# A change to a kernel

A Trainium2 kernel in raw Bass. Each change is traced through the code before it is run; then its result is given, and at the end why.

## The inputs

From the reference program:

~~~python
D_MODEL = 2048
BATCH = 1
SEQ = 256
DEPTH = 1
MEM_LEN = 256
HEAD_DIM = 64
RWKV_WIDTH = D_MODEL // 2
RWKV_HEADS = RWKV_WIDTH // HEAD_DIM
DECAY_LORA = max(32, int(round(1.8 * RWKV_WIDTH ** 0.5 / 32)) * 32)
AAA_LORA = max(32, int(round(1.8 * RWKV_WIDTH ** 0.5 / 32)) * 32)
GATE_LORA = max(32, int(round(0.6 * RWKV_WIDTH ** 0.8 / 32)) * 32)
GN_EPS = 64e-5
SWA_WIDTH = D_MODEL - RWKV_WIDTH
SWA_Q_HEADS = SWA_WIDTH // HEAD_DIM
SWA_KV_HEADS = max(1, SWA_Q_HEADS // 8)
SWA_GROUP = SWA_Q_HEADS // SWA_KV_HEADS
WINDOW = 128
BLOCK = 128
ROPE_THETA = 10000.0
SHIFT_COLS = 3 * RWKV_WIDTH + DECAY_LORA + AAA_LORA + GATE_LORA
SWA_COLS = SWA_WIDTH + 2 * SWA_KV_HEADS * HEAD_DIM
IN_COLS = SHIFT_COLS + SWA_COLS
XATTN_HEADS = 4
XATTN_HEAD_DIM = D_MODEL // XATTN_HEADS
D_FF = ((8 * D_MODEL // 3 + 255) // 256) * 256
RMS_EPS = 1e-6
NEG_INF = -1e30
kernel_name = 'hymba_rwkv7_swa_sink_macaron_layer'
~~~

The reference program's inputs, by name, type and shape:

~~~text
x: float32 [1, 256, 2048]
mem: float32 [1, 256, 2048]
f1_norm: float32 [1, 2048]
f1_gate: float32 [1, 2048, 5632]
f1_up: float32 [1, 2048, 5632]
f1_down: float32 [1, 5632, 2048]
mix_norm: float32 [1, 2048]
w_in: float32 [1, 2048, 4640]
b_in_attn: float32 [1, 1280]
rw_mu: float32 [1, 3360]
rw_w0: float32 [1, 1024]
rw_decay_up: float32 [1, 64, 1024]
rw_a0: float32 [1, 1024]
rw_aaa_up: float32 [1, 64, 1024]
rw_gate_up: float32 [1, 160, 1024]
rw_k_k: float32 [1, 1024]
rw_k_a: float32 [1, 1024]
rw_r_k: float32 [1, 16, 64]
rw_lnx_w: float32 [1, 1024]
rw_lnx_b: float32 [1, 1024]
attn_sinks: float32 [1, 16]
w_out: float32 [1, 2048, 2048]
b_out: float32 [1, 2048]
xa_norm: float32 [1, 2048]
mem_norm: float32 [1, 2048]
w_xq: float32 [1, 2048, 2048]
w_xkv: float32 [1, 2048, 4096]
w_xo: float32 [1, 2048, 2048]
f2_norm: float32 [1, 2048]
f2_gate: float32 [1, 2048, 5632]
f2_up: float32 [1, 2048, 5632]
f2_down: float32 [1, 5632, 2048]
final_norm: float32 [2048]
~~~

## The kernel

This version passes the check below. Parts that the changes do not touch are left out, as marked.

~~~python
from contextlib import ExitStack
import numpy as np
import concourse.bass as bass
from concourse import mybir
F32 = mybir.dt.float32
F32R = mybir.dt.float32r
ALU = mybir.AluOpType
ACT = mybir.ActivationFunctionType
AX_X = mybir.AxisListType.X
P = 128
D = 2048
T = 256
KT = D // P
# ... lines 14 to 18 left out
C = 1024
UN = C // P
# ... lines 21 to 25 left out
L = 64
# ... lines 27 to 29 left out
COLS = 2 * P
# ... lines 31 to 34 left out
STEPS = D_FF // COLS
# ... lines 36 to 105 left out
    def before(self, b, i=0, nb=0):
# ... lines 107 to 121 left out
def build(nc, A, out):
    W, B = Weights(), Blocks()
    full = [True] * 4
    V_UP1, B_UP1 = W.add(full, 2 * STEPS), B.add([0, 1], STEPS)
# ... lines 126 to 136 left out
    V_DOWN2, B_DOWN2 = W.add([True] * 11 + [False], 8), B.add([1, 0], 4)
    X1, MIX, MEM, XA, F2, FINAL = range(6)
    FILL_X, FILL_MIX, FILL_MEM, FILL_XA, FILL_F2 = range(5)
    ctx = ExitStack()
    with ctx:
# ... lines 142 to 144 left out
        def S(name):
            if name not in sems:
                sems[name] = ctx.enter_context(nc.semaphore(name))
            return sems[name]
        def need(eng, i, *names):
            for n in names:
                eng.wait_ge(S(n), i + 1)
# ... lines 152 to 160 left out
        sq = sb("sq", [P, 2, T])
        sqacc = sb("sqacc", [P, T])
        ones = sb("ones", [P, P])
        ident = sb("unit", [P, P])
        ms = sb("ms", [P, T])
        rstd = sb("rstd", [P, T])
        small = sb("small", [P, 152])
# ... lines 168 to 171 left out
        M = sb("M", [P, M_WORDS])
# ... lines 173 to 231 left out
        Yi = xview(1024, UN, P)
        gup = M[:, X0[0]:X0[0] + 2 * C].rearrange("p (a b) -> p a b", b=C)
# ... lines 234 to 238 left out
        Sc = view(512, UN, L)
# ... lines 240 to 244 left out
        KX = view(KT * T, KT, T)
        VX = view(2 * D, 2, D)
# ... lines 247 to 253 left out
        mid = ctx.enter_context(nc.psum_tensor("mid", [P, 4, 512], F32))
        bank = [mid[:, n, :] for n in range(4)]
        b8 = [bk.rearrange("p (u t) -> p u t", t=L) for bk in bank]
        b4 = [bk.rearrange("p (u t) -> p u t", t=P) for bk in bank]
        b2 = [bk.rearrange("p (u t) -> p u t", t=T) for bk in bank]
        two = [mid[:, 2 * n:2 * n + 2, :].rearrange("p b (u t) -> p (b u) t", t=P) for n in range(2)]
        dram_x = nc.dram_tensor("spill_x", (D, T), F32, kind="Internal").ap().rearrange("(t p) n -> p t n", p=P)
        dram_k = nc.dram_tensor("spill_k", (D, T), F32, kind="Internal").ap().rearrange("(t p) n -> p t n", p=P)
        dram_v = nc.dram_tensor("spill_v", (T, D), F32, kind="Internal").ap().rearrange("(t p) n -> p t n", p=P)
# ... lines 263 to 275 left out
        def pc(name, k=0):
            a = PCOL[name] + k
            return par[:, bass.ds(a, 1)] if not isinstance(a, int) else par[:, a:a + 1]
        def plain(eng):
            eng.sem_inc(S("passed"), 1)
        def per_unit(name):
            return par[:, PCOL[name]:PCOL[name] + UN].unsqueeze(2).to_broadcast([P, UN, L])
# ... lines 283 to 290 left out
        def load(sp, v, src, i=0, per=0):
            s, n = v % RING, W.uses(v, i, per)
            if W.count(v) > 1:
                sp.wait_ge(low_ready[s], n - 1)
                if not isinstance(i, int):
                    plain(sp)
            sp.dma_start(raw[:, s, :].rearrange("p (t n) -> p t n", n=src.shape[2]), src).then_inc(raw_landed[s], 16)
        def split_high(act, v, i=0, per=0):
            if W.missing(v):
                return
            s, n = v % RING, W.uses(v, i, per)
            act.wait_ge(raw_landed[s], 16 * n)
            if W.count(v) > 1:
                act.wait_ge(parts_used[s], n - 1)
            act.activation(parts[:, s, :, 0, :], raw[:, s, :].rearrange("p (t n) -> p t n", n=COLS), ACT.Copy)\
               .then_inc(high_ready[s], 1)
        def split_low(dve, v, i=0, per=0):
# ... lines 308 to 311 left out
            dve.tensor_tensor(parts[:, s, :, 1, :], raw[:, s, :].rearrange("p (t n) -> p t n", n=COLS),
                              parts[:, s, :, 0, :].bitcast(F32), ALU.subtract).then_inc(low_ready[s], 1)
        def ahead(split, eng, v, chunks, i=0, per=0):
            for j in range(chunks):
                split(eng, v + j + LEAD, i, per)
# ... lines 317 to 345 left out
        def copy_low(act, b, v_last, i=0, per=0):
            p = B.pair[b]
            act.wait_ge(parts_used[v_last % RING], W.uses(v_last, i, per))
            act.activation(low[:, p, :, :], acc[p][:, :, 1, :], ACT.Copy).then_inc(low_copied, 1)
        def add_low(dve, b, i=0, nb=0):
            p = B.pair[b]
            dve.wait_ge(low_copied, b + 1 + i * nb)
            dve.tensor_tensor(total[:, :, :], acc[p][:, :, 0, :], low[:, p, :, :], ALU.add).then_inc(bank_free[p], 1)
            dve.wait_ge(bank_free[p], 2 + B.before(b, i, nb))
        rb = rstd[:, :].unsqueeze(1).to_broadcast([P, 2, T])
        def fill_act(act, norm, gain, blk, src, fill):
            for e in range(2):
# ... lines 358 to 364 stand in the diff
            plain(act)
            act.activation(sq[:, :, :], src[:, bass.ds(2 * blk, 2), :], ACT.Square).then_inc(S("sq_ready"), 1)
        def fill_dve(dve, gain, blk, src, fill):
            dve.wait_ge(S("xs_high"), 8 * fill + blk + 1)
            for e in range(2):
                k = 2 * blk + e
                m = dve.scalar_tensor_tensor(xs[:, bass.ds(k, 1), 1, :], src[:, bass.ds(k, 1), :], pc(gain, k),
                                             xs[:, bass.ds(k, 1), 0, :].bitcast(F32), ALU.mult, ALU.subtract)
            m.then_inc(S("xs_ready"), 1)
        def filled(fill):
# ... lines 375 to 392 stand in the diff
                for e in range(2):
                    pe.matmul(to[:, 256 + e:257 + e], sqacc[:, e * P:(e + 1) * P], ones[:, 0:1],
                              start=True, stop=True)
            pe.matmul(to[:, 0:T], ones[:, :], sqacc[:, :], start=True, stop=True).then_inc(S("ms_ready"), 1)
        def norm_act(act, norm):
            act.wait_ge(S("ms_eps"), norm + 1)
            if norm == MEM:
                act.activation(small[:, 146:148], small[:, 144:146], ACT.Sqrt)
            act.activation(ms[:, :], ms[:, :], ACT.Sqrt).then_inc(S("root_ready"), 1)
        def norm_dve(dve, norm):
            dve.wait_ge(S("ms_ready"), norm + 1)
            to = bank[2 if norm == MEM else 0]
            if norm == MEM:
                dve.tensor_scalar(small[:, 144:146], to[:, 256:258], RMS_EPS, None, ALU.add)
            dve.tensor_scalar(ms[:, :], to[:, 0:T], RMS_EPS, None, ALU.add).then_inc(S("ms_eps"), 1)
            dve.wait_ge(S("root_ready"), norm + 1)
            if norm == MEM:
                dve.reciprocal(rcol[:, :], small[:, 146:148])
            dve.reciprocal(rstd[:, :], ms[:, :]).then_inc(S("dve_step"), 1)
# ... lines 412 to 415 left out
        def ffn_act(act, ffn, b0, v0, vend):
# ... lines 417 to 421 left out
            def up_part(b, v, step, i=0):
# ... lines 423 to 425 left out
                plain(act)
                act.activation(hs[:, bass.ds(step * 2, 2), 0, :], total[:, :, :], ACT.Copy)\
                   .then_inc(S("hidden_high"), 1)
            gate_part(b0, v0)
            with act.Fori(0, STEPS - 1) as i:
                ahead(split_high, act, v0 + 4, 4, i, 8)
                up_part(b0 + 1, v0 + 4, i, i)
                ahead(split_high, act, v0 + 8, 4, i, 8)
                gate_part(b0 + 2, v0 + 8, i)
            ahead(split_high, act, vend - 4, 4)
            up_part(b0 + 2 * STEPS - 1, vend - 4, STEPS - 1)
        def ffn_dve(dve, ffn, b0, v0, vend):
# ... lines 438 to 440 left out
            def up_part(b, step, i=0):
# ... lines 442 to 451 left out
                dve.tensor_tensor(hs[:, bass.ds(step * 2, 2), 1, :], total[:, :, :],
                                  hs[:, bass.ds(step * 2, 2), 0, :].bitcast(F32), ALU.subtract)\
                   .then_inc(S("hidden_split"), 1)
            gate_part(b0)
            with dve.Fori(0, STEPS - 1) as i:
                own.rounds(i, 2)
                ahead(split_low, dve, v0 + 4, 4, i, 8)
                up_part(b0 + 1, i, i)
                ahead(split_low, dve, v0 + 8, 4, i, 8)
                gate_part(b0 + 2, i)
            own.end(STEPS - 1)
            ahead(split_low, dve, vend - 4, 4)
            up_part(b0 + 2 * STEPS - 1, STEPS - 1)
        def ffn_pe(pe, ffn, b0, v0, vend, norm, fill):
            products(pe, b0, v0, 4, xs, filled(fill))
            norm_pe(pe, norm)
            with pe.Fori(0, STEPS - 1) as i:
# ... lines 469 to 475 left out
        def resid_act(act, res, b, v_last, blk, norm, gain, fill, i=0, per=0):
            copy_low(act, b, v_last, i, per)
            act.wait_ge(S("x_updated"), 8 * res + blk + 1)
            plain(act)
            if fill is None:
# ... lines 481 to 486 stand in the diff
            add_low(dve, b, i, nb)
            xx = x[:, bass.ds(2 * blk, 2), :]
            if bias:
                for e in range(2):
                    xe = x[:, bass.ds(2 * blk + e, 1), :]
                    m = dve.scalar_tensor_tensor(xe, total[:, e:e + 1, :], pc(bias, 2 * blk + e), xe, ALU.add, ALU.add)
            else:
                m = dve.scalar_tensor_tensor(xx, total[:, :, :], half, xx, ALU.mult, ALU.add)
            m.then_inc(S("x_updated"), 1)
            dve.wait_ge(S("x_updated"), 8 * res + blk + 1)
            if fill is not None:
                fill_dve(dve, gain, blk, x, fill)
        @block.sync
        def _(sp):
            def cols(name):
                return A[name].rearrange("(t p) n -> p t n", p=P)
            def piece(w, j, c0):
                return w[:, KC * j:KC * (j + 1), c0:c0 + COLS] if isinstance(c0, int) else \
                    w[:, KC * j:KC * (j + 1), bass.ds(c0, COLS)]
            def ffn(v_up, v_down, pre):
                wg, wu, wd = cols(pre + "_gate"), cols(pre + "_up"), cols(pre + "_down")
                for j in range(8):
                    load(sp, v_up + j, piece((wg, wu)[j // 4], j % 4, 0))
                with sp.Fori(0, STEPS - 1) as i:
                    for j in range(8):
                        load(sp, v_up + 8 + j, piece((wg, wu)[j // 4], j % 4, i * COLS + COLS), i, 8)
                with sp.Fori(0, 8) as i:
                    for j in range(11):
                        load(sp, v_down + j, piece(wd, j, i * COLS), i, 12)
            def square(v, name, c0=0, order=(0, 1, 2, 3)):
                w = cols(name)
                with sp.Fori(0, 8) as i:
                    for j in range(4):
                        load(sp, v + j, piece(w, order[j], i * COLS + c0), i, 4)
            ffn(V_UP1, V_DOWN1, "f1")
            win = cols("w_in")
            for b in range(4):
                for j in range(4):
# ... lines 525 to 531 stand in the diff
                load(sp, V_LORA + j, piece(win, j, LORA_COL))
            for j in range(2):
                load(sp, V_TAIL + j, win[:, 8 * j:8 * j + 8, TAIL_COL:TAIL_COL + P])
            with sp.Fori(0, 12) as i:
                for j in range(4):
                    load(sp, V_RKV + j, piece(win, j, i * COLS), i, 4)
            wkv = cols("w_xkv")
            for j in range(4):
                load(sp, V_MEM + j, piece(wkv, j, 0))
            with sp.Fori(0, TC - 1) as c:
                for m in range(1, 5):
                    for j in range(4):
                        load(sp, V_MEM + 4 * m + j, piece(wkv, j, mem_block(m, c)[1] * COLS), c, 16)
            for m in range(1, 4):
                for j in range(4):
                    load(sp, V_MEM + 4 * m + j, piece(wkv, j, mem_block(m, TC - 1)[1] * COLS), TC - 1, 16)
            square(V_OUT, "w_out", 0, (2, 3, 0, 1))
# ... lines 549 to 556 stand in the diff
        def _(pool):
            pool.memset(small[:, 140:141], 0.0).then_inc(bank_free[0], 1)
            pool.memset(small[:, 141:142], 0.0).then_inc(bank_free[1], 1)
            pool.memset(small[:, 142:143], 0.0).then_inc(S("sq_added"), 1)
            pool.memset(ones[:, :], 1.0 / D).then_inc(S("ones_ready"), 1)
            sum_squares(pool, X1)
            sum_squares(pool, MIX)
# ... lines 564 to 572 stand in the diff
            pool.dma_start(daw[0:64, :], A["rw_decay_up"]).then_inc(S("rw_tables"), 16)
            pool.dma_start(daw[64:128, :], A["rw_aaa_up"]).then_inc(S("rw_tables"), 16)
            pool.wait_ge(S("swa_done"), 4)
            pool.dma_start(dram_q, q_all).then_inc(S("y_spilled"), 16)
            for m in (Bh, Kh, Abd, AakT, Pm):
                pool.memset(m, 0.0).then_inc(S("rw_cleared"), 1)
            for p in range(2):
# ... lines 580 to 590 stand in the diff
                    .then_inc(S("X_pairs"), 1)
                need(pool, c, "X_pairs")
                pool.tensor_tensor(Xi, Xi, ident[:, :].unsqueeze(1).to_broadcast([P, UN, P]), ALU.add)
                for n in range(5):
                    if n:
                        pool.wait_ge(S("P_done"), c * 5 + n)
                    a = rwc["level"][0] + n * P
                    pool.tensor_tensor(Am, Araw, rwt[:, a:a + P].unsqueeze(1).to_broadcast([P, UN, P]), ALU.mult)\
                        .then_inc(S("Am"), 1)
            with pool.Fori(0, TC - 1) as c:
                masks(c)
# ... lines 602 to 608 stand in the diff
            pool.dma_start(x[:, 0:8, :], dram_x[:, 0:8, :]).then_inc(S("x_back"), 16)
            need(pool, 3, "gate_done")
            pool.dma_start(x[:, 8:16, :], dram_x[:, 8:16, :]).then_inc(S("x_back"), 16)
# ... lines 612 to 622 stand in the diff
            if kind == "pe":
                chunk_products(eng, b, v - j % 4, j % 4, 4, xs, None, i, 8, 2)
            elif kind == "act":
                split_high(eng, v + LEAD, i, 8)
                if j % 4 == 3:
                    copy_low(eng, b, v, i, 8)
            else:
                split_low(eng, v + LEAD, i, 8)
                if j % 4 == 3:
                    add_low(eng, b, i, 2)
                    shift_in(eng)
                    for e in range(2):
                        k = i * 4 + 2 * n + e
                        m = eng.scalar_tensor_tensor(rkv[:, bass.ds(k, 1), :], up[:, e:e + 1, :], pc("mu", k),
# ... lines 637 to 644 left out
        def mem_chunk(eng, kind, c, m, j, tiles=range(KC)):
# ... lines 646 to 650 left out
            elif kind == "act":
                split_high(eng, v + j + LEAD, c, 16)
                if j == 3:
                    copy_low(eng, b, v + 3, c, 16)
            else:
                split_low(eng, v + j + LEAD, c, 16)
                if j == 3:
                    add_low(eng, b, c, 4)
                    eng.wait_ge(kv_spilled[odd_one], c * 32 + 16 * (m // 2 + 1))
                    by = rcol[:, :].unsqueeze(2).to_broadcast([P, 2, T]) if by_token else rb
                    eng.tensor_tensor((gate, up)[odd_one][:, :, :], total[:, :, :], by, ALU.mult)\
                       .then_inc(S("kv_out"), 1)
        def mem_store(act, c, m):
            by_token, col = mem_block(m, c)
            act.wait_ge(S("kv_out"), c * 4 + m + 1)
            if by_token:
                dst = dram_v[:, :, bass.ds((col - 8) * COLS, COLS)]
            else:
                dst = dram_k[:, bass.ds(col * 2, 2), :]
            act.dma_start(dst, (gate, up)[m % 2][:, :, :]).then_inc(kv_spilled[m % 2], 16)
        XSCALE = float(D // 4) ** -0.5
        xmax, xneg, xsum, xrec = (small[:, 112 + 4 * n:116 + 4 * n] for n in range(4))
        mx, negm, es, sums, rden = (small[:, 72 + 8 * n:80 + 8 * n] for n in range(5))
        def halves(eng, dst, src, name, mask=None, scale=None):
            for h in range(2):
                rows, co = slice(h * HD, h * HD + HD), slice(h * L, h * L + L)
                if mask is not None:
                    m = eng.tensor_tensor(dst[rows, :, co], src[rows, :, :],
                                          mask[rows, :].unsqueeze(1).to_broadcast([HD, UN, L]), ALU.mult)
                elif scale is not None:
                    m = eng.tensor_tensor(dst[rows, :, co], src[rows, :, :], scale[rows, :, :], ALU.mult)
                elif eng is nc.scalar:
                    m = eng.activation(dst[rows, :, co], src[rows, :, :], ACT.Copy)
                else:
                    m = eng.tensor_copy(dst[rows, :, co], src[rows, :, :])
            if name:
                m.then_inc(S(name), 1)
        def bcast(table):
            return table.unsqueeze(1).to_broadcast([P, UN, L])
        def odd(m, b, e):
            return m.rearrange("p (n two b) -> p n two b", two=2, b=b)[:, :, e, :]
# ... lines 692 to 708 stand in the diff
                for u in range(2):
                    ahead(split_high, act, V_DOWN1 + 12 * u, 12, i, 24)
                    resid_act(act, 0, B_DOWN1 + u, V_DOWN1 + 12 * u + 10, 2 * i + u, MIX, "mix_norm", FILL_MIX, i, 24)
            ahead(split_high, act, V_Q, 4)
            norm_act(act, MIX)
            copy_low(act, B_Q, V_Q + 3)
            for b in range(1, 4):
                ahead(split_high, act, V_Q + 4 * b, 4)
                copy_low(act, B_Q + b, V_Q + 4 * b + 3)
            ahead(split_high, act, V_KV, 4)
            copy_low(act, B_KV, V_KV + 3)
            ahead(split_high, act, V_LORA, 4)
            copy_low(act, B_LORA, V_LORA + 3)
            need(act, 0, "v_turned", "vpad_cleared")
            for g in range(2):
                vp = vpad[:, g, :].rearrange("p (b e n) -> p b e n", b=2, e=2)
                for e in range(2):
                    m = act.activation(vp[:, :, e, e * HD:(e + 1) * HD],
                                       bank[1].rearrange("p (b n) -> p b n", n=P)[:, 0:2, g * HD:(g + 1) * HD],
                                       ACT.Copy)
            m.then_inc(S("vpad_ready"), 1)
            need(act, 0, "k_selected")
            act.activation(kpad, mid[:, 2:4, :].rearrange("p b (u t) -> p (b u) t", t=T), ACT.Copy)\
               .then_inc(S("kpad_ready"), 1)
            ahead(split_high, act, V_TAIL, 4)
            copy_low(act, B_TAIL, V_TAIL + 1)
# ... lines 735 to 741 stand in the diff
                square(act, MEM, i * 2, x)
                rkv_chunk(act, "act", i, 2)
                need(act, i, "sinks_less_max")
                act.activation(es, es, ACT.Exp).then_inc(S("sink_exp"), 1)
                for h in range(4):
                    act.activation(sc[:, h, 0:128], sc[:, h, 0:128], ACT.Exp, bias=negm[:, h:h + 1],
# ... lines 748 to 753 left out
                square(act, MEM, i * 2 + 1, x)
                need(act, i, "probs_turned")
                act.activation(pt, mid[:, 0:3, :].rearrange("p b (u t) -> p (b u) t", t=P), ACT.Copy)\
# ... lines 757 to 759 left out
            def prepare(n, step):
                if step == 0:
                    ts = bass.ds(n * L, L)
                    if not isinstance(n, int):
                        plain(act)
                    act.activation(tzc, lora[:, 0, ts], ACT.Copy).then_inc(S("tz_copied"), 1)
                    need(act, n, "kk_raw")
                    act.activation(t2, kk, ACT.Square).then_inc(S("kk_sq"), 1)
                if step == 1:
# ... lines 769 to 773 left out
                    act.activation(t2, b8[0], ACT.Sqrt).then_inc(S("kk_norm"), 1)
                if step == 2:
                    need(act, n, "cum_ready")
                    act.activation(Wx[:, :, 1:65], cum, ACT.Exp, scale=-DECAY)
                    act.activation(Winv, cum, ACT.Exp, scale=DECAY).then_inc(S("W_ready"), 1)
            def turn(n, *parts):
                for part in parts:
                    dst, src = ((Araw, two[0]), (Bh, two[1]), (Kh, two[0]), (Vc, b8[2]))[part]
                    need(act, n, ("A_prod", "B_turned", "K_turned", "V_turned")[part])
                    act.activation(dst, src, ACT.Copy).then_inc(S(("A_ready", "BT_ready", "KT_ready", "Vc_ready")[part]), 1)
            def scaled_blocks(n, *parts):
                ts = bass.ds(n * L, L)
# ... lines 786 to 790 left out
            def solve(c, more):
                for n in range(5):
                    act.wait_ge(S("P_done"), c * 5 + n + 1)
                    act.activation(Pm, two[0], ACT.Copy).then_inc(S("P_ready"), 1)
# ... lines 795 to 807 left out
            def mem_split(g):
                last = V_RKV + 44 + g
                act.wait_ge(parts_used[last % RING], W.uses(last))
                for e in range(2):
                    fill_act(act, MEM, "mem_norm", 2 * g + e, x, FILL_MEM)
# ... lines 813 to 832 left out
            norm_act(act, MEM)
# ... lines 834 to 839 left out
            def round_(c, more):
                solve(c, more)
                need(act, c, "R_done")
                act.activation(Rc, b8[0], ACT.Copy).then_inc(S("R_ready"), 1)
                mem(c, 5)
                need(act, c, "U_done")
                act.activation(Uc, b8[1], ACT.Copy).then_inc(S("U_ready"), 1)
                mem(c, 6)
                need(act, c, "y_done")
                act.activation(cum, b8[2], ACT.Copy).then_inc(S("y_copied"), 1)
                mem(c, 7)
                need(act, c, "S_new")
                halves(act, Sbd, Sc, None)
                need(act, c, "y_centred")
                act.activation(t2, t1, ACT.Square).then_inc(S("y_sq"), 1)
                mem(c, 8)
                need(act, c, "y_var")
                act.activation(t2, t2, ACT.Sqrt).then_inc(S("y_root"), 1)
# ... lines 858 to 866 left out
            with act.Fori(0, TC - 1) as c:
# ... lines 868 to 871 left out
            for g in range(2):
                act.activation(hs[:, YT0 + 8 + 4 * g:YT0 + 12 + 4 * g, 0, :], y_swa[:, 4 * g:4 * g + 4, :], ACT.Copy)\
                   .then_inc(S("y_high"), 1)
            for g in range(4):
                act.wait_ge(S("y_gated"), g + 1)
                act.activation(hs[:, YT0 + 2 * g:YT0 + 2 * g + 2, 0, :], rkv[:, 2 * g:2 * g + 2, :], ACT.Copy)\
                   .then_inc(S("y_high"), 1)
            with act.Fori(0, 4) as i:
                for u in range(2):
                    ahead(split_high, act, V_OUT + 4 * u, 4, i, 8)
                    resid_act(act, 1, B_OUT + u, V_OUT + 4 * u + 3, 2 * i + u, XA, "xa_norm", FILL_XA, i, 8)
            ahead(split_high, act, V_XQ, 4)
            norm_act(act, XA)
            copy_low(act, B_XQ, V_XQ + 3)
            with act.Fori(0, 3) as i:
                for u in range(1, 3):
                    ahead(split_high, act, V_XQ + 4 * u, 4, i, 8)
                    copy_low(act, B_XQ + u, V_XQ + 4 * u + 3, i, 8)
            ahead(split_high, act, V_XQ + 28, 4)
            copy_low(act, B_XQ + 7, V_XQ + 31)
            def x_exp(h):
                act.wait_ge(S("x_negmax"), h + 1)
                for q in range(2):
                    k = 2 * (h % 2) + q
                    m = act.activation(SX[:, k, :], b2[h % 2][:, q, :], ACT.Exp, scale=XSCALE,
                                       bias=xneg[:, k:k + 1], accum_out=xsum[:, k:k + 1])
                m.then_inc(S("x_exp"), 1)
            def x_out(h):
                act.wait_ge(S("x_turned"), h + 1)
                act.activation(PX[:, 2 * (h % 2):2 * (h % 2) + 2, :], b2[2], ACT.Copy).then_inc(S("x_probs"), 1)
                for g in range(2):
                    act.wait_ge(S("o_done"), 2 * h + g + 1)
                    a = YT0 + 4 * h + 2 * g
                    act.activation(hs[:, a:a + 2, 0, :], b2[3 - g], ACT.Copy).then_inc(S("o_high"), 1)
# ... lines 906 to 910 left out
            with act.Fori(0, 4) as i:
                for u in range(2):
                    ahead(split_high, act, V_XO + 4 * u, 4, i, 8)
                    resid_act(act, 2, B_XO + u, V_XO + 4 * u + 3, 2 * i + u, F2, "f2_norm", FILL_F2, i, 8)
            ahead(split_high, act, V_UP2, 4)
            norm_act(act, F2)
            ffn_act(act, 1, B_UP2, V_UP2, V_DOWN2)
# ... lines 918 to 927 stand in the diff
            dve.wait_ge(S("par_landed"), 16)
            for b in range(8):
                dve.wait_ge(S(f"x_landed{b // 2}"), 16)
                fill_dve(dve, "f1_norm", b, x, FILL_X)
                if b % 2:
                    split_low(dve, V_UP1 + b // 2)
            ahead(split_low, dve, V_UP1 + 1, 3)
            norm_dve(dve, X1)
            ffn_dve(dve, 0, B_UP1, V_UP1, V_DOWN1)
            with dve.Fori(0, 4) as i:
                for u in range(2):
                    ahead(split_low, dve, V_DOWN1 + 12 * u, 12, i, 24)
                    resid_dve(dve, 0, B_DOWN1 + u, 2 * i + u, "mix_norm", FILL_MIX, 0.5, None, i, 2)
            ahead(split_low, dve, V_Q, 4)
            norm_dve(dve, MIX)
            def scaled(b, dst, bias, k, name):
# ... lines 944 to 947 left out
                dve.tensor_tensor(dst, dst, par[:, a:a + 2].unsqueeze(2).to_broadcast([P, 2, T]), ALU.add)\
                   .then_inc(S(name), 1)
            scaled(B_Q, q_all[:, 0:2, :], "b_q", 0, "q_in")
            for b in range(1, 4):
                ahead(split_low, dve, V_Q + 4 * b, 4)
                scaled(B_Q + b, q_all[:, 2 * b:2 * b + 2, :], "b_q", 2 * b, "q_in")
            ahead(split_low, dve, V_KV, 4)
            scaled(B_KV, k_v, "b_kv", 0, "kv_in")
            ahead(split_low, dve, V_LORA, 4)
            dve.wait_ge(S("swa_tables"), 16)
            need(dve, 0, "k_swapped", "kv_in")
            dve.tensor_tensor(ktmp, bank[0][:, 0:T], sc_("sin"), ALU.mult)
# ... lines 960 to 962 left out
            def lora_part(b, dst, ntiles, mu):
# ... lines 964 to 966 left out
                for e in range(ntiles):
                    m = dve.scalar_tensor_tensor(dst[:, e, :], up[:, e, :], pc(mu, e), shifted[:, e, 1:257],
                                                 ALU.mult, ALU.add)
                m.then_inc(S("lora_ready"), 1)
            lora_part(B_LORA, lora[:, 0:2, :], 2, "mu_lora")
            ahead(split_low, dve, V_TAIL, 4)
            lora_part(B_TAIL, lora[:, 2:3, :], 1, "mu_tail")
            need(dve, 0, "vpad_ready")
            with dve.Fori(0, 4) as i:
                own.rounds(i, 11)
                qi = q_all[:, bass.ds(i * 2, 2), :]
# ... lines 978 to 980 left out
                cosb = sc_("cos").unsqueeze(1).to_broadcast([P, 2, T])
                sinb = sc_("sin").unsqueeze(1).to_broadcast([P, 2, T])
# ... lines 983 to 987 left out
                dve.tensor_scalar(vg, vpad[:, bass.ds(i // 2, 1), :].rearrange("p a (b n) -> p (a b) n", n=P), 1.0, None,
# ... lines 989 to 991 left out
                for h in range(4):
                    dve.wait_ge(S("swa_scores"), i * 4 + h + 1)
                    m = dve.scalar_tensor_tensor(sc[:, h, :], bank[h][:, 0:384], HD ** -0.5, sc_("band"),
# ... lines 995 to 1000 left out
                sink = par[:, bass.ds(i * 4 + PCOL["sinks"], 4)].unsqueeze(1).to_broadcast([P, 2, 4])
# ... lines 1002 to 1014 left out
                dve.tensor_tensor(sc[:, :, 0:128], sc[:, :, 0:128], rden[:, 0:4].unsqueeze(2).to_broadcast([P, 4, 128]),
                                  ALU.mult)
                dve.tensor_tensor(sc[:, :, 128:384], sc[:, :, 128:384],
                                  rden[:, 4:8].unsqueeze(2).to_broadcast([P, 4, 256]), ALU.mult)\
# ... lines 1019 to 1085 left out
            def solve(c, more):
                for n, b in enumerate(LEVELS):
                    dve.wait_ge(S("Y_more"), c * 5 + n + 1)
                    yo = Yi.rearrange("p u (n two b) -> p (u n) two b", two=2, b=b)[:, :, 1, :]
                    dve.tensor_tensor(yo, yo, bank[2].rearrange("p (n b) -> p n b", b=b), ALU.add)\
                       .then_inc(S("Y_level"), 1)
                    if n < 4:
                        dve.wait_ge(S("X_more"), c * 4 + n + 1)
                        xo = Xi.rearrange("p u (n two b) -> p (u n) two b", two=2, b=b)[:, :, 0, :]
                        dve.tensor_tensor(xo, xo, bank[3].rearrange("p (n b) -> p n b", b=b), ALU.add)\
# ... lines 1096 to 1099 left out
            def round_(c, more):
                ts = bass.ds(c * L, L)
# ... lines 1102 to 1111 left out
                dve.tensor_tensor(Sc, Sc, b8[3], ALU.add).then_inc(S("S_sum"), 1)
                need(dve, c, "S_sum")
                dve.tensor_tensor(Sc, Sc, WL.unsqueeze(2).to_broadcast([P, UN, L]), ALU.mult).then_inc(S("S_new"), 1)
# ... lines 1115 to 1131 left out
                else:
                    mem(c, 9, 10, 11)
                    for g in range(2):
                        need(dve, g, "y_high")
                        t = slice(YT0 + 8 + 4 * g, YT0 + 12 + 4 * g)
# ... lines 1137 to 1177 left out
            scale_b(0)
            values(8, 9, 10, 11)
            take_k(0)
            values(12)
            mem_split(0)
            values(13)
# ... lines 1184 to 1197 stand in the diff
                round_(c, True)
            own.end(TC - 1)
            round_(TC - 1, False)
            for g in range(4):
                need(dve, g, "gate_done")
                dve.tensor_tensor(rkv[:, 2 * g:2 * g + 2, :], rkv[:, 2 * g:2 * g + 2, :], b2[g], ALU.mult)\
                   .then_inc(S("y_gated"), 1)
            for g in range(4):
                need(dve, 2 + g, "y_high")
                t = slice(YT0 + 2 * g, YT0 + 2 * g + 2)
# ... lines 1208 to 1210 left out
            with dve.Fori(0, 4) as i:
                for u in range(2):
                    ahead(split_low, dve, V_OUT + 4 * u, 4, i, 8)
                    resid_dve(dve, 1, B_OUT + u, 2 * i + u, "xa_norm", FILL_XA, 1.0, "b_out", i, 2)
            ahead(split_low, dve, V_XQ, 4)
            norm_dve(dve, XA)
            def x_query(b, blk, i=0):
                add_low(dve, b, i, 2)
                dve.tensor_tensor(QX[:, bass.ds(2 * blk, 2), :], total[:, :, :], rb, ALU.mult).then_inc(S("xq_ready"), 1)
            x_query(B_XQ, 0)
            with dve.Fori(0, 3) as i:
                for u in range(1, 3):
                    ahead(split_low, dve, V_XQ + 4 * u, 4, i, 8)
                    x_query(B_XQ + u, 2 * i + u, i)
            ahead(split_low, dve, V_XQ + 28, 4)
# ... lines 1226 to 1233 left out
            def x_norm(h):
# ... lines 1235 to 1238 left out
                dve.tensor_tensor(SX[:, k:k + 2, :], SX[:, k:k + 2, :],
                                  xrec[:, k:k + 2].unsqueeze(2).to_broadcast([P, 2, T]), ALU.mult)\
# ... lines 1241 to 1254 left out
            with dve.Fori(0, 4) as i:
                for u in range(2):
                    ahead(split_low, dve, V_XO + 4 * u, 4, i, 8)
                    resid_dve(dve, 2, B_XO + u, 2 * i + u, "f2_norm", FILL_F2, 1.0, None, i, 2)
            ahead(split_low, dve, V_UP2, 4)
            norm_dve(dve, F2)
            ffn_dve(dve, 1, B_UP2, V_UP2, V_DOWN2)
            with dve.Fori(0, 3) as i:
                for u in range(2):
                    ahead(split_low, dve, V_DOWN2 + 12 * u, 12, i, 24)
                    resid_dve(dve, 3, B_DOWN2 + u, 2 * i + u, None, None, 0.5, None, i, 2)
            for u in range(6, 8):
# ... lines 1267 to 1276 stand in the diff
            pe.wait_ge(S("ident_landed"), 16)
            ffn_pe(pe, 0, B_UP1, V_UP1, V_DOWN1, X1, FILL_X)
            with pe.Fori(0, 4) as i:
                for u in range(2):
                    products(pe, B_DOWN1 + u, V_DOWN1 + 12 * u, 11, hs, hidden(0), i, 24, 2)
            products(pe, B_Q, V_Q, 4, xs, filled(FILL_MIX))
# ... lines 1283 to 1288 left out
            need(pe, 0, "kv_in")
            pe.matmul(bank[0][:, 0:T], sc_("swap"), k_v[:, 0, :], start=True, stop=True).then_inc(S("k_swapped"), 1)
            for e in range(2):
                m = pe.transpose(bank[1][:, e * P:(e + 1) * P], k_v[:, 1, e * P:(e + 1) * P], ident[:, :])
# ... lines 1293 to 1298 left out
            for t in range(KT):
# ... lines 1300 to 1306 left out
                m = pe.matmul(acc[0][:, 0, 1, :], parts[:, s, a, 1, c0:c0 + P], xs[:, t, 0, :],
                              start=False, stop=t == KT - 1, skip_group_check=True)
# ... lines 1309 to 1313 left out
            with pe.Fori(0, 4) as i:
# ... lines 1315 to 1317 left out
                pe.matmul(bank[0], sc_("swap"), q_all[:, bass.ds(i * 2, 2), :], start=True, stop=True)\
# ... lines 1319 to 1321 left out
                for h in range(4):
                    kp = kpad[:, bass.ds(i // 2 * 2 + h % 2, 1), :]
                    pe.matmul(bank[h][:, 0:128], qg[:, h // 2, 0:128], kp[:, :, 0:128], start=True, stop=True)
                    pe.matmul(bank[h][:, 128:384], qg[:, h // 2, 128:256], kp[:, :, :], start=True, stop=True)\
# ... lines 1326 to 1328 left out
                for piece in range(3):
                    for h in range(4):
                        m = pe.transpose(bank[piece][:, h * P:(h + 1) * P], sc[:, h, piece * P:(piece + 1) * P],
# ... lines 1332 to 1335 left out
                for e in range(2):
                    for q in range(2):
                        terms = [(0, o, 0) for o in range(2)] if q == 0 else \
                            [(blk, o, 1 + blk) for o in range(2) for blk in range(2)]
                        for n, (blk, o, piece) in enumerate(terms):
                            m = pe.matmul(b2[3][:, e, q * P:(q + 1) * P], vg[:, 2 * blk + o, :],
# ... lines 1342 to 1353 left out
            def prepare(n, step):
                if step == 0:
                    need(pe, n, "tz_copied")
                    for h in range(2):
                        rows = slice(64 * h, 64 * h + 64)
# ... lines 1359 to 1362 left out
                if step == 1:
                    need(pe, n, "kk_sq")
                    pe.matmul(bank[0], rc("same_head"), t2, start=True, stop=True).then_inc(S("kk_sum"), 1)
# ... lines 1366 to 1387 left out
            def solve(c, more):
                need(pe, c, "KT_ready", "Vc_ready", "Y_init")
                for n, b in enumerate(LEVELS):
# ... lines 1391 to 1398 left out
                    units(lambda u: two[0][:, u, :], lambda u: Am[:, u, :], lambda u: Yi[:, u, :], "P_done")
# ... lines 1400 to 1408 left out
            def round_(c, more):
                solve(c, more)
                for u in range(UN):
                    pe.matmul(b8[0][:, u, :], Abd[:, u, :], Sc[:, u, :], start=True, stop=False, skip_group_check=True)
# ... lines 1413 to 1418 left out
                units(lambda u: b8[1][:, u, :], lambda u: Yi[:, u, :], lambda u: Rc[:, u, :], "U_done")
# ... lines 1420 to 1436 left out
                pe.matmul(bank[0], rc("same_head"), cum, start=True, stop=True).then_inc(S("y_sum"), 1)
                need(pe, c, "rkr", "S_sum")
                pe.matmul(bank[3], rc("same_head"), Rc, start=True, stop=True).then_inc(S("bonus_sum"), 1)
                mem(c, 8)
                need(pe, c, "y_sq")
                pe.matmul(bank[1], rc("same_head"), t2, start=True, stop=True).then_inc(S("y_sqsum"), 1)
# ... lines 1443 to 1476 left out
            norm_pe(pe, MEM)
            values(15)
            mem_chunk(pe, "pe", 0, 0, 0)
            mem_chunk(pe, "pe", 0, 0, 1)
            prod_a(0)
            mem_chunk(pe, "pe", 0, 0, 2)
            pe.wait_ge(S("ms_eps"), MEM + 1)
            turn_b(0)
# ... lines 1485 to 1496 stand in the diff
                    u = 2 * g + e
                    pe.matmul(b2[g][:, e, :], gup[:, 0, u * P:(u + 1) * P], lora[:, 1, :], start=True, stop=False,
                              skip_group_check=True)
                    m = pe.matmul(b2[g][:, e, :], gup[:, 1, u * P:(u + 1) * P], lora[:, 2, :], start=False, stop=True,
                                  skip_group_check=True)
# ... lines 1502 to 1504 left out
            with pe.Fori(0, 4) as i:
                for u in range(2):
                    products(pe, B_OUT + u, V_OUT + 4 * u, 4, hs, mixed, i, 8, 2, first_tile=YT0, order=(2, 3, 0, 1))
            products(pe, B_XQ, V_XQ, 4, xs, filled(FILL_XA))
            norm_pe(pe, XA)
            with pe.Fori(0, 3) as i:
# ... lines 1511 to 1517 stand in the diff
                    pe.wait_ge(S("x_exp"), h - 1)
                for q in range(2):
                    for t in range(4):
                        m = pe.matmul(b2[h % 2][:, q, :], QX[:, 4 * h + t, q * P:(q + 1) * P], KX[:, 4 * h + t, :],
                                      start=t == 0, stop=t == 3)
                m.then_inc(S("x_scores"), 1)
            def x_out(h):
# ... lines 1525 to 1533 left out
                for g in range(2):
                    for e in range(2):
                        a = h * 512 + (2 * g + e) * P
                        for t in range(2):
                            m = pe.matmul(b2[3 - g][:, e, :], VX[:, t, a:a + P], PX[:, 2 * (h % 2) + t, :],
# ... lines 1539 to 1548 left out
            with pe.Fori(0, 4) as i:
                for u in range(2):
                    products(pe, B_XO + u, V_XO + 4 * u, 4, hs, attended, i, 8, 2, first_tile=YT0)
            ffn_pe(pe, 1, B_UP2, V_UP2, V_DOWN2, F2, FILL_F2)
            with pe.Fori(0, 4) as i:
                for u in range(2):
                    products(pe, B_DOWN2 + u, V_DOWN2 + 12 * u, 11, hs, hidden(1), i, 24, 2)
            norm_pe(pe, FINAL)
def kernel(**inputs):
# ... lines 1558 to 1563 left out
    arrays, A = {}, {}
    def dram(name, a):
        arrays[name] = _np.ascontiguousarray(a)
        A[name] = nc.dram_tensor(name, a.shape, _mybir.dt.from_np(a.dtype), kind="ExternalInput").ap()
# ... lines 1568 to 1570 left out
    columns_of = {
# ... lines 1572 to 1576 left out
        "sinks": _np.broadcast_to(f["attn_sinks"][0], (P, 16)), "final_norm": tiles(f["final_norm"]),
    }
    for n in ("f1_norm", "mix_norm", "mem_norm", "xa_norm", "f2_norm"):
# ... lines 1580 to 1585 left out
    dram("mem_t", f["mem"][0].T)
# ... lines 1587 to 1590 left out
    build(nc, A, out)
    r = _run(nc, [arrays], core_ids=[0])
    return _np.ascontiguousarray(r.results[0]["out_t"].T).reshape(1, T, D)
~~~

## The check

Each version is built for the chip and then run in the instruction-level simulator with its race detector on. The run must end, and the outputs must be finite and agree with the reference within bounds. A version can fail by a data race, a semaphore race, a deadlock, NaN or inf, wrong values, a read of memory that it has not written, or a refusal by the build. The simulator fills memory that was never written with NaN and refuses most reads of bytes that still belong to an earlier tile. The race detector takes semaphore waits and drains, with what follows from them, as order. Queue order serves between TensorE's matmuls and transposes, except in the row-tile case below; on another engine it does not order a compute instruction's write after an earlier compute instruction's read, whatever the distance. It also counts as data races, when nothing orders them, two engines on one PSUM bank and 32-partition quadrant, reads included; two matmuls from different row tiles of one tiling mode into one bank and quadrant; and two Pool instructions in which different Q7 cores both read or both write the same 16 partitions, the cores being counted from each operand's start partition. A wait on an engine's compute instruction covers its earlier compute instructions. Most reads of SBUF or PSUM bytes last written under another tensor's name are refused, padding included.

## Change 1, to the kernel above

~~~diff
--- before.py
+++ after.py
@@ -358,7 +358,7 @@
                 k = 2 * blk + e
                 m = act.activation(xs[:, bass.ds(k, 1), 0, :], src[:, bass.ds(k, 1), :], ACT.Copy, scale=pc(gain, k))
             m.then_inc(S("xs_high"), 1)
-            if norm != MEM:
+            if norm not in (X1, MEM):
                 square(act, norm, blk, src)
         def square(act, norm, blk, src):
             act.wait_ge(S("sq_added"), 16 * norm + 2 * blk + 1)
@@ -375,18 +375,25 @@
             def ready(pe, j):
                 pe.wait_ge(S("xs_ready"), 8 * fill + 2 * (j + 1))
             return ready
-        def sum_squares(pool, norm):
+        def sum_squares(pool, norm, blocks=8):
             if norm:
                 pool.wait_ge(S("ms_ready"), norm)
             pool.memset(sqacc[:, :], 0.0).then_inc(S("sq_cleared"), 1)
             pool.wait_ge(S("sq_cleared"), norm + 1)
-            with pool.Fori(0, 8) as blk:
+            with pool.Fori(0, blocks) as blk:
                 pool.wait_ge(S("sq_ready"), 8 * norm + blk + 1)
                 pool.tensor_tensor(sqacc[:, :], sqacc[:, :], sq[:, 0, :], ALU.add).then_inc(S("sq_added"), 1)
                 pool.wait_ge(S("sq_added"), 16 * norm + 2 * blk + 2)
                 pool.tensor_tensor(sqacc[:, :], sqacc[:, :], sq[:, 1, :], ALU.add).then_inc(S("sq_added"), 1)
                 pool.wait_ge(S("sq_added"), 16 * norm + 2 * blk + 3)
         def norm_pe(pe, norm):
+            if norm == FINAL:
+                pe.wait_ge(S("sq_added"), 16 * norm + 15)
+                pe.matmul(bank[0][:, 0:T], ones[:, :], sqacc[:, :], start=True, stop=False)
+                pe.wait_ge(S("sq_ready"), 8 * norm + 8)
+                pe.matmul(bank[0][:, 0:T], ones[:, :], sq[:, 0, :], start=False, stop=False)
+                pe.matmul(bank[0][:, 0:T], ones[:, :], sq[:, 1, :], start=False, stop=True).then_inc(S("ms_ready"), 1)
+                return
             pe.wait_ge(S("sq_added"), 16 * norm + 17)
             to = bank[2 if norm == MEM else 0]
             if norm == MEM:
@@ -481,6 +488,9 @@
                 act.wait_ge(S("sq_added"), 2 * (8 * norm + blk) + 1)
                 plain(act)
                 act.activation(sq[:, :, :], x[:, bass.ds(2 * blk, 2), :], ACT.Square).then_inc(S("sq_ready"), 1)
+                for e in range(2):
+                    xe = x[:, bass.ds(2 * blk + e, 1), :]
+                    act.activation(xe, xe, ACT.Copy, scale=pc(gain, 2 * blk + e))
             else:
                 fill_act(act, norm, gain, blk, x, fill)
         def resid_dve(dve, res, b, blk, gain, fill, half, bias=None, i=0, nb=0):
@@ -525,7 +535,7 @@
                     load(sp, V_Q + 4 * b + j, piece(win, j, Q_COL + COLS * b))
                 if b == 0:
                     sp.wait_ge(S("x_updated"), 8)
-                    sp.dma_start(dram_x, x[:, :, :]).then_inc(S("x_spilled"), 16)
+                sp.dma_start(dram_x[:, 4 * b:4 * b + 4, :], x[:, 4 * b:4 * b + 4, :]).then_inc(S("x_spilled"), 16)
             for j in range(4):
                 load(sp, V_KV + j, piece(win, j, KV_COL))
             for j in range(4):
@@ -549,8 +559,11 @@
             square(V_XQ, "w_xq")
             square(V_XO, "w_xo")
             ffn(V_UP2, V_DOWN2, "f2")
-            for g in range(4):
-                sp.wait_ge(S("out_ready"), g + 1)
+            for g in (0, 1, 3, 2):
+                if g == 3:
+                    sp.wait_ge(S("last_out_ready"), 1)
+                else:
+                    sp.wait_ge(S("out_ready"), g + 1)
                 sp.dma_start(out_v[:, 4 * g:4 * g + 4, :], x[:, 4 * g:4 * g + 4, :]).then_inc(S("stored"), 16)
             sp.wait_ge(S("stored"), 64)
         @block.gpsimd
@@ -564,9 +577,11 @@
             pool.dma_start(swt, A["swa_consts"]).then_inc(S("swa_tables"), 16)
             pool.memset(vpad[:, :, :], 0.0).then_inc(S("vpad_cleared"), 1)
             pool.memset(shifted[:, :, 0:1], 0.0).then_inc(S("shift_cleared"), 1)
-            pool.wait_ge(S("x_spilled"), 16)
             pool.wait_ge(S("xs_ready"), 8 * FILL_MEM)
-            pool.dma_start(x[:, :, :], A["mem_t"].rearrange("(t p) n -> p t n", p=P)).then_inc(S("mem_landed"), 16)
+            mem_in = A["mem_t"].rearrange("(t p) n -> p t n", p=P)
+            for g in range(4):
+                pool.wait_ge(S("x_spilled"), 16 * (g + 1))
+                pool.dma_start(x[:, 4 * g:4 * g + 4, :], mem_in[:, 4 * g:4 * g + 4, :]).then_inc(S("mem_landed"), 16)
             sum_squares(pool, MEM)
             pool.wait_ge(S("swa_probs"), 4)
             pool.dma_start(rwt, A["rw_consts"]).then_inc(S("rw_tables"), 16)
@@ -580,11 +595,11 @@
                 pool.memset(small[:, 148 + p:149 + p], 0.0).then_inc(kv_spilled[p], 16)
             pool.wait_ge(S("rw_tables"), 48)
             pool.wait_ge(S("xs_ready"), 8 * FILL_MEM + 4)
-            pool.memset(Yi, 0.0).then_inc(S("Y_cleared"), 1)
+            pool.memset(Yi, 0.0).then_inc(S("pool_cleared"), 1)
             pool.wait_ge(S("rkv_ready"), 12)
             pool.memset(Vbd, 0.0)
             pool.memset(Sbd, 0.0)
-            pool.memset(Sc, 0.0).then_inc(S("state_cleared"), 1)
+            pool.memset(Sc, 0.0).then_inc(S("pool_cleared"), 1)
             def masks(c):
                 need(pool, c, "A_ready")
                 pool.tensor_tensor(Xi, Araw, rc("pair").unsqueeze(1).to_broadcast([P, UN, P]), ALU.mult)\
@@ -602,7 +617,7 @@
             masks(TC - 1)
             pool.dma_start(y_swa, dram_q).then_inc(S("y_back"), 16)
             pool.wait_ge(S("P_done"), 5 * TC)
-            pool.memset(gup[0:96, 1, :], 0.0).then_inc(S("gup_cleared"), 1)
+            pool.memset(gup[0:96, 1, :], 0.0).then_inc(S("pool_cleared"), 1)
             pool.dma_start(gup[:, 0, :], A["rw_gate_up"][0:128, :]).then_inc(S("gup_landed"), 16)
             pool.dma_start(gup[96:128, 1, :], A["rw_gate_up"][128:160, :]).then_inc(S("gup_landed"), 16)
             need(pool, TC - 1, "U_done")
@@ -612,11 +627,20 @@
             need(pool, 5, "y_split")
             for p in range(2):
                 pool.wait_ge(kv_spilled[p], 16 * 9)
-            pool.dma_start(KX, dram_k).then_inc(S("kv_back"), 16)
-            pool.dma_start(VX, dram_v).then_inc(S("kv_back"), 16)
+            for g in range(4):
+                pool.wait_ge(S("x_updated"), 8 + g + 1)
+                pool.dma_start(KX[:, 4 * g:4 * g + 4, :], dram_k[:, 4 * g:4 * g + 4, :]).then_inc(S("kv_back"), 16)
+            for g in range(4):
+                pool.wait_ge(S("x_updated"), 8 + 5 + g if g < 3 else 16)
+                pool.dma_start(VX[:, :, 512 * g:512 * g + 512], dram_v[:, :, 512 * g:512 * g + 512])\
+                    .then_inc(S("kv_back"), 16)
             sum_squares(pool, XA)
             sum_squares(pool, F2)
-            sum_squares(pool, FINAL)
+            sum_squares(pool, FINAL, 7)
+            pool.wait_ge(S("root_ready"), FINAL + 1)
+            pool.wait_ge(S("rstd_ready"), 1)
+            pool.tensor_tensor(x[:, 12:16, :], x[:, 12:16, :], rstd[:, :].unsqueeze(1).to_broadcast([P, 4, T]),
+                               ALU.mult).then_inc(S("last_out_ready"), 1)
         def rkv_chunk(eng, kind, i, j, n0=0):
             n = n0 + j // 4
             v, b = V_RKV + 4 * n0 + j, B_RKV + n
@@ -692,17 +716,26 @@
         @block.scalar
         def _(act):
             act.dma_start(par[:, :], A["params"]).then_inc(S("par_landed"), 16)
+            need(act, 0, "ones_ready")
+            act.activation(small[:, 150:151], ones[:, 0:1], ACT.Square)
             xin = A["x_t"].rearrange("(t p) n -> p t n", p=P)
             for g in range(4):
                 act.dma_start(x[:, 4 * g:4 * g + 4, :], xin[:, 4 * g:4 * g + 4, :]).then_inc(S(f"x_landed{g}"), 16)
             act.dma_start(ident[:, :], A["ident"]).then_inc(S("ident_landed"), 16)
             act.wait_ge(S("par_landed"), 16)
-            for b in range(8):
-                act.wait_ge(S(f"x_landed{b // 2}"), 16)
-                fill_act(act, X1, "f1_norm", b, x, FILL_X)
-                if b % 2:
-                    split_high(act, V_UP1 + b // 2)
-            ahead(split_high, act, V_UP1 + 1, 3)
+            for g in range(4):
+                act.wait_ge(S(f"x_landed{g}"), 16)
+                fill_act(act, X1, "f1_norm", 2 * g, x, FILL_X)
+                fill_act(act, X1, "f1_norm", 2 * g + 1, x, FILL_X)
+                split_high(act, V_UP1 + g)
+                if g:
+                    square(act, X1, 2 * g - 2, x)
+                    square(act, X1, 2 * g - 1, x)
+            split_high(act, V_UP1 + 4)
+            square(act, X1, 6, x)
+            square(act, X1, 7, x)
+            split_high(act, V_UP1 + 5)
+            split_high(act, V_UP1 + 6)
             norm_act(act, X1)
             ffn_act(act, 0, B_UP1, V_UP1, V_DOWN1)
             with act.Fori(0, 4) as i:
@@ -735,7 +768,7 @@
             need(act, 1, "lora_ready")
             act.activation(lora[0:64, 0, :], lora[0:64, 0, :], ACT.Tanh)
             act.activation(lora[:, 1:3, :], lora[:, 1:3, :], ACT.Sigmoid).then_inc(S("lora_act"), 1)
-            act.wait_ge(S("mem_landed"), 16)
+            act.wait_ge(S("mem_landed"), 64)
             with act.Fori(0, 4) as i:
                 for j in range(2):
                     rkv_chunk(act, "act", i, j)
@@ -918,10 +951,12 @@
             with act.Fori(0, 3) as i:
                 for u in range(2):
                     ahead(split_high, act, V_DOWN2 + 12 * u, 12, i, 24)
-                    resid_act(act, 3, B_DOWN2 + u, V_DOWN2 + 12 * u + 10, 2 * i + u, FINAL, None, None, i, 24)
+                    resid_act(act, 3, B_DOWN2 + u, V_DOWN2 + 12 * u + 10, 2 * i + u, FINAL, "final_norm", None, i, 24)
             for u in range(6, 8):
                 ahead(split_high, act, V_DOWN2 + 12 * u, 12)
-                resid_act(act, 3, B_DOWN2 + u, V_DOWN2 + 12 * u + 10, u, FINAL, None, None)
+                if u == 7:
+                    act.activation(small[:, 150:151], ones[:, 0:1], ACT.Sqrt)
+                resid_act(act, 3, B_DOWN2 + u, V_DOWN2 + 12 * u + 10, u, FINAL, "final_norm", None)
             norm_act(act, FINAL)
         @block.vector
         def _(dve):
@@ -1184,14 +1219,14 @@
             mem_split(1)
             values(14)
             mem_split(2)
-            need(dve, 0, "Y_cleared")
+            need(dve, 0, "pool_cleared")
             take_b(0)
             values(15)
             mem_split(3)
             norm_dve(dve, MEM)
             for j in range(4):
                 mem_chunk(dve, "dve", 0, 0, j)
-            need(dve, 0, "state_cleared")
+            need(dve, 1, "pool_cleared")
             take_v(0)
             with dve.Fori(0, TC - 1) as c:
                 own.rounds(c, 11)
@@ -1267,10 +1302,10 @@
                 ahead(split_low, dve, V_DOWN2 + 12 * u, 12)
                 resid_dve(dve, 3, B_DOWN2 + u, u, None, None, 0.5)
             norm_dve(dve, FINAL)
-            for k in range(KT):
-                m = dve.scalar_tensor_tensor(x[:, k, :], x[:, k, :], pc("final_norm", k), rstd[:, :], ALU.mult, ALU.mult)
-                if k % 4 == 3:
-                    m.then_inc(S("out_ready"), 1)
+            dve.sem_inc(S("rstd_ready"), 1)
+            for g in range(3):
+                dve.tensor_tensor(x[:, 4 * g:4 * g + 4, :], x[:, 4 * g:4 * g + 4, :],
+                                  rstd[:, :].unsqueeze(1).to_broadcast([P, 4, T]), ALU.mult).then_inc(S("out_ready"), 1)
         @block.tensor
         def _(pe):
             need(pe, 0, "ones_ready")
@@ -1485,12 +1520,12 @@
             turn_k(0)
             mem_chunk(pe, "pe", 0, 0, 3)
             turn_v(0)
-            need(pe, 0, "state_cleared")
+            need(pe, 1, "pool_cleared")
             with pe.Fori(0, TC - 1) as c:
                 round_(c, True)
             round_(TC - 1, False)
             pe.wait_ge(S("gup_landed"), 32)
-            need(pe, 0, "gup_cleared")
+            need(pe, 2, "pool_cleared")
             need(pe, TC - 1, "bonus", "y_var")
             for g in range(4):
                 for e in range(2):
@@ -1511,7 +1546,7 @@
                 for u in range(1, 3):
                     products(pe, B_XQ + u, V_XQ + 4 * u, 4, xs, None, i, 8, 2)
             products(pe, B_XQ + 7, V_XQ + 28, 4, xs)
-            pe.wait_ge(S("kv_back"), 32)
+            pe.wait_ge(S("kv_back"), 128)
             def x_scores(h):
                 pe.wait_ge(S("xq_ready"), 2 * h + 2)
                 if h >= 2:
~~~

### Trace

1. The diff, hunk by hunk:
 - `fill_act` no longer squares for X1.
 - `sum_squares` takes a block count. `norm_pe(FINAL)` adds block 7 straight from `sq` into `bank[0]`, on `sq_added`, `sq_ready` and `ms_ready`.
 - `resid_act` with `fill is None` scales `x` in place on ACT.
 - The spill of `x` to `dram_x` is split into four DMAs on `x_spilled`.
 - The store order becomes 0, 1, 3, 2, with `last_out_ready`.
 - The `mem_t` load is split into four, each behind `x_spilled`; `mem_landed` now totals 64.
 - `Y_cleared`, `state_cleared` and `gup_cleared` merge into `pool_cleared`.
 - The KX/VX reload is split into eight DMAs behind `x_updated` 9 to 16; `kv_back` totals 128.
 - Pool scales `x[:, 12:16]` after `root_ready` and `rstd_ready`; DVE scales the other groups.
 - The ACT prologue is reordered, with an extra one-column activation into `small[:, 150:151]`; another stands before the last `resid_act`.
 - The `final_norm` gain moves to ACT.

2. X1 prologue. Do the squares keep their counts? Calls run 0,1 (at g=1), 2,3, 4,5, then 6,7. `square` waits `sq_added >= 2*blk+1`: 1 for block 0, given by the memset of `small[:, 142:143]`, and 15 for block 7. Pool waits `sq_ready >= blk+1` in the same order. `split_high(V_UP1 + 4)` now precedes squares 6 and 7. Any `parts_used` wait in it needs only PE's first products, which wait on `xs_ready` and not on squares. No cycle here. `small[:, 150:151]` lies inside the 152 columns, and `ones` is read after `ones_ready`.

3. FINAL sum. FINAL is 5. Pool's first seven blocks take `sq_added` from 81 to 95, and PE waits 16*5+15 = 95. ACT's block 7 square waits 2*(40+7)+1 = 95, then PE waits `sq_ready >= 48`. The start/stop flags form one group of three matmuls over the same 256 columns of `bank[0]`. The counts close.

4. In-place scale on ACT. `act.activation(sq[:, :, :], x[...], ACT.Square).then_inc(S("sq_ready"), 1)` reads two tiles of `x`; the next instructions are `act.activation(xe, xe, ACT.Copy, scale=...)`, which write them. Is anything between the read and the write? No wait on `sq_ready` stands there. The check says queue order outside TensorE does not order a write after an earlier read. This is a same-engine data race in residual 3, late in the run.

5. Spill and `mem_t` load. SP waits `x_updated >= 8` at b=0 and spills x[0:4], then loads four pieces and spills x[4:8], and so on. Nothing on SP waits on `x_spilled`. Pool waits 16, 32, 48, 64 and overwrites the matching group. Can 16 be met by increments of spill 1 while spill 0 still reads? The Trainium skill's DMA page says completion is not FIFO per issuing engine, and that two DMAs in flight on one semaphore can satisfy an intermediate count early. The intermediate waits are therefore ambiguous in principle. In practice four ring loads with `low_ready` waits separate the spills, so on a usual schedule spill 0 lands long before spill 1 is issued. This is a possible semaphore race, not one certain on every schedule. `mem_landed` is waited only at its total, 64, and is sound.

6. `pool_cleared`. Pool increments once after Yi, once after Sc, once after `gup`. The waits `need(..., 0/1/2)` become 1, 2, 3, in Pool's program order. The Sc memset's increment follows the memsets of Vbd and Sbd, and a wait on an engine's compute instruction covers its earlier compute instructions. This closes.

7. KX/VX reload. Pool runs `pool.wait_ge(S("x_updated"), 8 + g + 1)` for g = 0..3: 9, 10, 11, 12. Then it waits 13, 14, 15, 16 for VX. Only afterwards does it run `sum_squares(pool, XA)`. Does the producer of `x_updated` 11 need Pool's XA sums?
 - `x_updated` is 8 after residual 0. Residual 1 adds one per block, by DVE in `resid_dve(dve, 1, ...)`.
 - DVE's `add_low` for each block waits `low_copied`, which ACT's `copy_low` gives at the head of `resid_act` for that block.
 - ACT runs `resid_act(act, 1, ..., XA, "xa_norm", FILL_XA, ...)`. Its last branch is `fill_act`, and XA = 3 is not in (X1, MEM), so `square(act, 3, blk, x)` is called.
 - `square` waits `sq_added >= 48 + 2*blk + 1`.

8. Trips by hand. After MEM, `sq_added` = 1 + 3*16 = 49.
 - Block 0: ACT copies low, DVE makes `x_updated` 9, ACT fills `xs`, its square waits 49 and passes, and `sq_ready` becomes 25. Pool passes 9 and issues KX group 0.
 - Block 1: ACT copies low, DVE makes `x_updated` 10, Pool passes 10. ACT fills `xs`, then its square waits `sq_added >= 51`. Both missing increments come from Pool's XA block 0 adds.
 - Block 2: DVE needs the next `low_copied`. ACT issues it only after the block 1 square, so `x_updated` stays at 10.
 - Pool stands at `wait_ge(S("x_updated"), 11)` for g=2 and never reaches `sum_squares(pool, XA)`.

9. Could another engine break this? `sq_added` is incremented only by Pool's memset of `small[:, 142:143]` and `sum_squares`. Each DVE block increments `x_updated` once, matching its own wait `8 * res + blk + 1`. ACT's stream has no `copy_low` for block 2 ahead of the block 1 square. The cycle is Pool (x_updated 11) -> DVE (low_copied, block 2) -> ACT (sq_added 51) -> Pool. It does not depend on timing. Before the change, Pool only issued the two loads and entered the sums at once.

10. Output tail. `root_ready` 6 covers ACT's earlier in-place scales for Pool and DVE. `dve.sem_inc(S("rstd_ready"), 1)` is not attached to the reciprocal, and the lines after that reciprocal in `norm_dve`, which may wait on `dve_step`, are left out; no finding rests on it. Stores 0, 1, 3, 2 wait `out_ready` 1, 2, `last_out_ready` 1, `out_ready` 3. DVE's third increment is group 2, so that count closes.

11. Weighing. The in-place scale race of step 4 lies after the stall and is not reached. The shared `x_spilled` of step 5 is earlier in time, and a strict detector could name it first, but it depends on overlap of two spills. The cycle of steps 7 to 9 holds on every schedule: Pool holds back the XA sums for residual blocks that cannot proceed without them. The forecast is a hang in the `w_out` residual, with the semaphore race as the main alternative.

Verdict before the run: it deadlocks (chance of passing: 2 in 100).

### Result

The version failed with a semaphore race.

~~~text
SemaphoreRace: SP (I-236) increments semaphore 124:x_spilled from 16 to 32 and is not ordered after Pool (I-862)'s wait for it >= 16, which can be met by SP (I-227) (incremented it to 16) and also by this update: on hardware the wait may pass after either.
~~~

## Trying a fix

Step 5 found this. I-227 and I-236 are SP's first two spills; their shared `x_spilled` can give Pool's I-862 its 16 from either. Ordering each spill after the previous completion cures it without another semaphore. Steps 4 and 7 to 9 name two further faults, mended here as well.

~~~diff
--- before.py
+++ after.py
@@ -376,10 +376,10 @@
                 pe.wait_ge(S("xs_ready"), 8 * fill + 2 * (j + 1))
             return ready
-        def sum_squares(pool, norm, blocks=8):
+        def sum_squares(pool, norm, blocks=8, each=None):
             if norm:
                 pool.wait_ge(S("ms_ready"), norm)
             pool.memset(sqacc[:, :], 0.0).then_inc(S("sq_cleared"), 1)
             pool.wait_ge(S("sq_cleared"), norm + 1)
-            with pool.Fori(0, blocks) as blk:
+            def add_block(blk):
                 pool.wait_ge(S("sq_ready"), 8 * norm + blk + 1)
                 pool.tensor_tensor(sqacc[:, :], sqacc[:, :], sq[:, 0, :], ALU.add).then_inc(S("sq_added"), 1)
@@ -387,4 +387,11 @@
                 pool.tensor_tensor(sqacc[:, :], sqacc[:, :], sq[:, 1, :], ALU.add).then_inc(S("sq_added"), 1)
                 pool.wait_ge(S("sq_added"), 16 * norm + 2 * blk + 3)
+            if each is not None:
+                for blk in range(blocks):
+                    each(blk)
+                    add_block(blk)
+            else:
+                with pool.Fori(0, blocks) as blk:
+                    add_block(blk)
         def norm_pe(pe, norm):
             if norm == FINAL:
@@ -489,4 +496,6 @@
                 plain(act)
                 act.activation(sq[:, :, :], x[:, bass.ds(2 * blk, 2), :], ACT.Square).then_inc(S("sq_ready"), 1)
+                act.wait_ge(S("sq_ready"), 8 * norm + blk + 1)
+                plain(act)
                 for e in range(2):
                     xe = x[:, bass.ds(2 * blk + e, 1), :]
@@ -536,4 +545,6 @@
                 if b == 0:
                     sp.wait_ge(S("x_updated"), 8)
+                else:
+                    sp.wait_ge(S("x_spilled"), 16 * b)
                 sp.dma_start(dram_x[:, 4 * b:4 * b + 4, :], x[:, 4 * b:4 * b + 4, :]).then_inc(S("x_spilled"), 16)
             for j in range(4):
@@ -628,12 +639,13 @@
             for p in range(2):
                 pool.wait_ge(kv_spilled[p], 16 * 9)
-            for g in range(4):
-                pool.wait_ge(S("x_updated"), 8 + g + 1)
-                pool.dma_start(KX[:, 4 * g:4 * g + 4, :], dram_k[:, 4 * g:4 * g + 4, :]).then_inc(S("kv_back"), 16)
-            for g in range(4):
-                pool.wait_ge(S("x_updated"), 8 + 5 + g if g < 3 else 16)
-                pool.dma_start(VX[:, :, 512 * g:512 * g + 512], dram_v[:, :, 512 * g:512 * g + 512])\
-                    .then_inc(S("kv_back"), 16)
-            sum_squares(pool, XA)
+            def reload(blk):
+                g = blk % 4
+                pool.wait_ge(S("x_updated"), 8 + blk + 1)
+                if blk < 4:
+                    pool.dma_start(KX[:, 4 * g:4 * g + 4, :], dram_k[:, 4 * g:4 * g + 4, :]).then_inc(S("kv_back"), 16)
+                else:
+                    pool.dma_start(VX[:, :, 512 * g:512 * g + 512], dram_v[:, :, 512 * g:512 * g + 512])\
+                        .then_inc(S("kv_back"), 16)
+            sum_squares(pool, XA, 8, reload)
             sum_squares(pool, F2)
             sum_squares(pool, FINAL, 7)
~~~

SP's waits at 16, 32 and 48 order every later spill after the increments that Pool counted. Pool's reload of block k now precedes only the add of block k, so the XA sums advance with `x_updated`. ACT waits for its own square, 41 to 48, before scaling `x`. All totals stay. The remaining risk is the unprinted end of `norm_dve` behind `rstd_ready`, and a later fault hidden until now; a pass is likely. Chance of passing: 77 in 100.

The patched version passed the check.

The pass confirms the three repairs together; the hunks for steps 4 and 7 to 9 were not tested alone, and the patched version was not run on a chip. The patch cures the `x_spilled` fault and gives up the overlap of successive spills: SP now holds its later loads behind them too. The forecast's "precedes only the add of block k" is too narrow: each `x_updated` wait in `reload` also precedes the adds of all later blocks.

## Why change 1 failed

For a wait for at least a count, a DMA's increment that it did not count must be ordered after the wait, or after the increments that it did count. The message reports that the first order is missing, and SP's loop gives neither, since nothing on SP waits for a spill before it issues the next. The Trainium skill's DMA page gives the mechanism: the engines of one DMA finish independently, so two DMAs in flight can fill an intermediate count.

Before change 1, one spill and a wait for its whole count protected these lines.

A chip can be harmed. Pool could load `mem_t` over `x[:, 0:4, :]` while a slow engine still reads it for the spill, leaving wrong residual rows in `dram_x`. That needs two spills to overlap across four loads; not run.

The trace in hindsight. Step 5 found the pair, then discounted it: "This is a possible semaphore race, not one certain on every schedule." It assumed that the time taken by four loads counts. The checker asks for order, so the report does not need a real overlap. Step 11 repeated this, saying the race "depends on overlap of two spills", and ranked a cycle in the later `w_out` residual above a fault met while `mem_t` is loaded. The SP loop and Pool's order show that the spills come first.

The cycle of steps 7 to 9 recounts correctly: `sq_added` stands at 49, ACT's block 1 square needs 51, and Pool waits for `x_updated` 11 before the XA sums. It is a likely later fault, which no run reached. The patched version lacks it: `reload` keeps the `x_updated` waits but runs inside `sum_squares`, one before each block's adds. Step 4's hazard is also gone there, though the in-place write stays, since `act.wait_ge(S("sq_ready"), 8 * norm + blk + 1)` precedes the scaling.

To carry over. When one DMA is split into several on one semaphore, check each wait below the total: unless the next DMA's issue is ordered after that wait, or after the increments that the wait counts, it is a semaphore race however far apart the DMAs seem, and it should be ranked by where it is met first.
